# A change to a kernel

A Trainium2 kernel in raw Bass. Each change is traced through the code before it is run; then its result is given, and at the end why.

## The inputs

From the reference program:

~~~python
D_MODEL = 1024
BATCH = 1
SEQ = 512
DEPTH = 2
N_MEM = 256
EPS = 1e-6
SC_WIDTH = D_MODEL // 2
SC_GROUPS = 8
CONV_K = 3
POOL_WIDTH = D_MODEL // 2
POOL_WINDOWS = (2, 4, 8, 16)
POOL_GROUP = POOL_WIDTH // len(POOL_WINDOWS)
EVEN_IN = 3 * SC_WIDTH + POOL_WIDTH
EVEN_MIX = SC_WIDTH + POOL_WIDTH
ML_HEADS = 4
ML_HEAD_DIM = 128
ML_WIDTH = ML_HEADS * ML_HEAD_DIM
ML_CHUNK = 64
MLA_HEADS = 8
QK_NOPE = 64
QK_ROPE = 32
V_DIM = 64
Q_LORA = 384
KV_LORA = 256
MLA_WIDTH = MLA_HEADS * V_DIM
Q_BLOCK = 128
ROPE_THETA = 10000.0
ODD_SIZES = (ML_WIDTH, ML_WIDTH, ML_WIDTH, ML_WIDTH, 2 * ML_HEADS, Q_LORA, KV_LORA, QK_ROPE)
ODD_SPLIT = tuple(int(v) for v in np.cumsum(ODD_SIZES)[:-1])
ODD_IN = sum(ODD_SIZES)
ODD_MIX = ML_WIDTH + MLA_WIDTH
XA_HEADS = 4
XA_HEAD_DIM = 128
XA_WIDTH = XA_HEADS * XA_HEAD_DIM
FFN_HIDDEN = ((8 * D_MODEL + 3 * 256 - 1) // (3 * 256)) * 256
N_EVEN = (DEPTH + 1) // 2
N_ODD = DEPTH // 2
D_MIX = D_MODEL
N_DIRS = 2
DN_HEADS = 4
DN_DK = 128
def setup_inputs(seed=0):
    out = dict(first_inputs(seed))
    for name, value in second_inputs(seed + 1).items():
        if name != "x":
            out[name + "_2"] = value
    return out
def setup_inputs(seed=0):
    import zlib
    import numpy as np
    out = dict(_drawn_inputs(seed))
    spreads = {}
    factors = {'norm_xattn_g': 4.639,
     'mem_norm_g': 3.179,
     'od_q_norm_g': 8.0,
     'od_kv_norm_g': 6.548,
     'ffn1_norm_2': 3.444,
     'dn_norm_2': 19.439,
     'hy_f_freq_2': 8.0,
     'hy_norm_2': 13.217,
     'ffn2_norm_2': 5.882,
     'final_norm_2': 8.42}
    for name, (base, spread) in spreads.items():
        noise = np.random.default_rng([zlib.crc32(name.encode()), seed]).standard_normal(out[name].shape)
        drawn = base * np.exp(spread * noise) if base else spread * noise
        out[name] = __import__('jax').numpy.asarray(drawn.astype(out[name].dtype))
    for name, factor in factors.items():
        out[name] = (out[name] * factor).astype(out[name].dtype)
    return out
~~~

## The kernel

This version passes the check below. Parts that the changes do not touch are left out, as marked.

~~~python
from contextlib import ExitStack
import numpy as np
import concourse.bass as bass
from concourse import mybir
ALU = mybir.AluOpType
ACT = mybir.ActivationFunctionType
AX = mybir.AxisListType
F32 = mybir.dt.float32
F32R = mybir.dt.float32r
P = 128
S = 512
TC = S // P
D = 1024
# ... lines 14 to 19 left out
EVEN_ORDER = [3, 2, 1, 0]
# ... lines 21 to 33 left out
        self.src, self.c0 = src, c0
# ... lines 35 to 39 left out
        self.nb, self.kc, self.upb, self.bpu = nb, kc, upb, bpu
# ... lines 41 to 51 left out
def linear(name, nblocks, kc, upb=1, bpu=1, out="fm", **kw):
# ... lines 53 to 179 left out
def units_plain(w, kc=None):
    kc = w.shape[0] // P
# ... lines 182 to 192 left out
def pack_weights(t, stages):
    even = [c * P for c in EVEN_ORDER]
    units = []
    for st in stages:
# ... lines 197 to 205 left out
        elif n == "ev_out":
            rows = t["ev_w_out"][0].reshape(2, 4, P, D)[:, EVEN_ORDER]
# ... lines 208 to 266 left out
    at, out = 0, {}
# ... lines 268 to 288 left out
    out, at = {}, 0
# ... lines 290 to 322 left out
    at, where = 0, {}
# ... lines 324 to 350 left out
def const_columns():
    ident = np.eye(P, dtype=np.float32)
# ... lines 353 to 367 left out
    at, where = 0, {}
# ... lines 369 to 372 left out
def build(nc, wall, xT, memT, params, consts, pos, poolw, params2, consts2, feats, decays, mats, filters, out):
# ... lines 374 to 379 left out
    with ctx:
        top = [(nc.sbuf_base + 255) // 256 * 256]
        def place(name, shape, dt=F32, at=None):
            size = 4 * int(np.prod(shape[1:]))
            size = (size + 31) // 32 * 32
            where = top[0] if at is None else at
            if at is None:
                top[0] += size
            assert where + size <= nc.sbuf_usable_end, (name, where + size, nc.sbuf_usable_end)
            return nc.alloc_sbuf_tensor_at(name, shape, dt, offset=where)
        def arena(start):
            at = [start]
            def put(name, shape, dt=F32):
                t = place(name, shape, dt, at=at[0])
                at[0] += (4 * int(np.prod(shape[1:])) + 31) // 32 * 32
                return t
            put.at = at
            return put
        def sem(name):
            return ctx.enter_context(nc.semaphore(name))
# ... lines 400 to 404 left out
        raw_at = top[0]
# ... lines 406 to 411 left out
        CON = place("CON", [P, n_const])
        ONES = place("ONES", [P, P])
        EPSC = place("EPSC", [P, 1])
        T = place("T", [P, 2, S])
# ... lines 416 to 420 left out
        put = arena(low)
        HIDH = put("HIDH", [P, KF, S], F32R)
        HIDL = put("HIDL", [P, KF, S], F32R)
        put = arena(low)
# ... lines 425 to 440 left out
        put = arena(low)
# ... lines 442 to 447 left out
        put = arena(low)
# ... lines 449 to 461 left out
        put = arena(put.at[0] - 4 * (2 + 4 + 8 + 8) * S)
# ... lines 463 to 473 left out
        ident = CON[:, ccol["ident"][0]:ccol["ident"][0] + P]
# ... lines 475 to 488 left out
        ACC = ctx.enter_context(nc.psum_tensor("ACC", [P, 4, S], F32))
        MIX = ctx.enter_context(nc.psum_tensor("MIX", [P, 4, S], F32))
# ... lines 491 to 589 left out
        dn_qe = sem("dn_qe")
        dn_at = sem("dn_at")
        dn_zero = sem("dn_zero")
# ... lines 593 to 600 stand in the diff
        dn_y = sem("dn_y")
        dn_yc = sem("dn_yc")
        dn_t = sem("dn_t")
# ... lines 604 to 626 left out
        kf_sp = sem("kf_sp")
        kf_ev = sem("kf_ev")
# ... lines 629 to 641 left out
        def periods(eng, st, body):
# ... lines 643 to 647 left out
            if hi - lo > 2 and not unrolled(st):
                with eng.Fori(lo, hi) as i:
# ... lines 650 to 655 left out
        class Steps:
            def __init__(self, eng, s):
                self.eng, self.sem, self.n = eng, s, 0
            def __call__(self, ins):
                self.n = self.n + 1
                ins.then_inc(self.sem, 1)
                self.eng.wait_ge(self.sem, self.n)
# ... lines 663 to 680 left out
        def unit_columns(n, add, st):
            if isinstance(add, int):
                return P * unit_tiles[n + add]
# ... lines 684 to 694 stand in the diff
            return MIX[:, 2, :] if h < 3 else ACC[:, 3 if after_cells % 2 == 0 else 0, :]
        def bank_order(st, n):
            turned = n % 2 and hyena_out[st.layer].b0 % 2
# ... lines 698 to 713 left out
        put = arena(low)
# ... lines 715 to 734 left out
        put = arena(hh_at)
        AT = put("AT", [P, 4, 2, TC, P])
        XIT = put("XIT", [P, 2, 4 * TC, P])
        put = arena(raw_at)
        XI = put("XI", [P, 2, 4 * TC, P])
        WT = place("WT", [P, 4, 2, TC, P], at=put.at[0])
        BG = put("BG", [P, 32, 32])
        BA = put("BA", [P, 32, 32])
        BX = put("BX", [P, 32, 32])
# ... lines 744 to 753 stand in the diff
        INV = place("INV", [P, 2, 2, 2, 256], at=e1_at)
        KS = place("KS", [P, 2, 4, S], at=e1_at + 4 * 4 * S)
# ... lines 756 to 758 left out
        ZT = place("ZT", [P, 4, S], at=raw_at + 4 * 16 * S)
# ... lines 760 to 762 left out
        FS0 = place("FS0", [P, 2, 4, S], at=hl_at)
        FS1 = place("FS1", [P, 4, S], at=raw_at + 4 * 4 * S)
        FS1A = place("FS1A", [P, 2, S], at=raw_at + 4 * (8 + 6) * S)
        FS1B = place("FS1B", [P, 2, S], at=raw_at + 4 * (8 + 8 + 2) * S)
        FWK = place("FWK", [P, 2, 2, 2, 256], at=raw_at + 4 * (8 + 8 + 4) * S)
        KR = [place(f"KR{o}", [P, 2, 4, S], at=(x_at, raw_at)[o]) for o in range(2)]
        x_kept = nc.dram_tensor("x_kept", (P, KD, S), F32).ap()
        spectra = nc.dram_tensor("spectra", (2, P, 2, 4, S), F32).ap()
        PT2 = place("PT2", [P, 4, S], at=hh_at + 4 * 4 * S)
        YT = place("YT", [P, 4, S], at=hl_at + 4 * 4 * S)
        FEAT = place("FEAT", [33, S], at=(nc.sbuf_usable_end - 4 * S) // 32 * 32)
        DEST.update({"DQ": DQ, "DZ": DZ, "HY": HY})
        for n, (at, w) in pcol2.items():
# ... lines 776 to 779 left out
        def _(sp):
            sp.dma_start(PAR[:], params).then_inc(par_landed, 16)
            sp.dma_start(RAW[0][:, 0:8 * P], wall[0:1, :, 0:8 * P]).then_inc(half_landed, 16)
            sp.dma_start(X[:, 0:2, :], xT[:, 0:2, :]).then_inc(x_landed[0], 16)
            sp.dma_start(RAW[0][:, 8 * P:], wall[0:1, :, 8 * P:]).then_inc(w_landed[0], 16)
            sp.dma_start(X[:, 2:4, :], xT[:, 2:4, :]).then_inc(x_landed[1], 16)
            sp.dma_start(X[:, 4:8, :], xT[:, 4:8, :]).then_inc(x_landed[2], 16)
            def load(st, i, j):
# ... lines 788 to 790 left out
                if not (isinstance(i, int) and n + add < 2):
                    sp.wait_ge(w_hi, n + add - 1)
                    sp.wait_ge(w_lo, n + add - 1)
                cols = unit_tiles[n] * P
                sp.dma_start(RAW[n % 2][:, 0:cols], wall[bass.ds(n + add, 1), :, 0:cols])\
                    .then_inc(w_landed[n % 2], 16)
            for st in stages:
                if st.kind == "delta":
                    L = st.layer
                    for h in range(4):
                        sp.wait_ge(dn_at, 4 * L + h + 1)
                        for b in range(4):
                            rows = slice(32 * b, 32 * b + 32)
                            for d in range(2):
                                sp.dma_start(blocks_in.rearrange("(d b h c) r x -> d b h r c x", d=2, b=4, h=4)[d, b, h],
                                             DT[rows, h, d, :, rows]).then_inc(blocks_sent, 16)
# ... lines 807 to 819 stand in the diff
                    periods(sp, st, lambda i: [load(st, i, j) for j in range(len(in_period(st, i)) * st.upb // st.bpu)])
            for k in range(KD // 2):
                sp.wait_ge(out_ready, k + 1)
                sp.dma_start(out[:, 2 * k:2 * k + 2, :], X[:, 2 * k:2 * k + 2, :]).then_inc(out_done, 16)
            sp.wait_ge(out_done, 16 * KD // 2)
        @block.gpsimd
        def _(pool):
# ... lines 827 to 831 left out
            for st in stages:
# ... lines 833 to 838 left out
                    pool.dma_start(CON2[:], consts2).then_inc(side_landed, 16)
                if st.kind == "delta":
                    l = st.layer
# ... lines 842 to 850 stand in the diff
                        pool.tensor_tensor(E1[:, h, :], E1[:, h, :], DQ[:, h, :], ALU.mult).then_inc(dn_qe, 1)
                        pool.wait_ge(dn_kq, 4 * l + h + 1)
                        pool.wait_ge(dn_qe, 8 * l + 2 * h + 1)
                        pool.tensor_tensor(DQ[:, h, :], DQ[:, h, :], T[:, h % 2, :], ALU.mult).then_inc(dn_qe, 1)
                    for n in range(8):
# ... lines 856 to 862 stand in the diff
                    for i in range(2):
                        pool.wait_ge(kf_out[i], 64 * (l + 1))
                    pool.dma_start(KR[0][:], spectra[0]).then_inc(kf_back[0], 16)
                    pool.wait_ge(dn_t, 12 * (l + 1))
                    pool.dma_start(FWK[:].rearrange("p a b c d -> p (a b c d)"), mats[:, 0:2048]).then_inc(hy_m, 16)
# ... lines 868 to 892 left out
        def _(pe):
# ... lines 894 to 897 left out
            def keep_clock(bank, n):
                for _ in range(n):
                    pe.matmul(bank[:, 0:P], ONES[:], ONES[:], start=True, stop=True)
            def pe_linear(st):
# ... lines 902 to 904 left out
                def period(i):
# ... lines 906 to 913 left out
                    for j in in_period(st, i):
# ... lines 915 to 922 left out
                        for q in range(st.upb):
# ... lines 924 to 935 left out
                            if isinstance(i, int) and i == j == q == 0:
                                keep_clock(ACC[:, 2 * pair, :], BRIDGE.get(st.name, 0))
# ... lines 938 to 1016 left out
            def joined_opening(st, norm):
                def products(j, ms, ks):
                    bank, slot = 2 * ((st.b0 + j) % 2), (st.u0 + j) % 2
# ... lines 1020 to 1040 left out
            def cells_opening(st):
                cell = st.hall - 4
                def products(j, ms, ks):
                    bank, slot = 2 * ((st.b0 + j) % 2), (st.u0 + j) % 2
# ... lines 1045 to 1146 left out
            def pe_xattn(st):
# ... lines 1148 to 1157 left out
                def turn(h):
# ... lines 1159 to 1161 left out
                    for mc in range(MC):
                        for tc in range(TC):
                            mm = pe.transpose(MIX[:, mc, tc * P:tc * P + P],
                                              XP[:, h % 2, tc, mc * P:mc * P + P], ident)
# ... lines 1166 to 1186 left out
            def pe_prep(st):
                L = st.layer
                if st.step == 2:
# ... lines 1190 to 1196 left out
                    for tc in range(TC):
                        mm = pe.transpose(MIX[:, 3, 16 * tc:16 * tc + 16], DZ[0:16, 4, tc * P:tc * P + P], ident[0:16, 0:16])
# ... lines 1199 to 1213 left out
            def pe_delta(st):
# ... lines 1215 to 1218 left out
                def sums_of_g(h):
                    to = ACC[:, 0:2] if h % 2 == 0 else MIX[:, 2:4]
# ... lines 1221 to 1223 left out
                    for d in range(2):
                        for c in range(TC):
                            mm = pe.matmul(to[:, d, c * P:c * P + P], g8[:, c, 4 * d + h:4 * d + h + 1].to_broadcast([P, P]),
                                           tri if d == 0 else triT, start=True, stop=True)
                    mm.then_inc(dn_gb, 1)
                def products(h):
                    if h:
                        pe.wait_ge(dn_at, 4 * L + h)
                    for c in range(TC):
                        cs = slice(c * P, c * P + P)
                        mm = pe.matmul(ACC[:, 2 + c // 2, 256 * (c % 2):256 * (c % 2) + 256], DQ[:, 4 + h, cs],
                                       DQ[:, h:h + 5:4, cs], start=True, stop=True)
                    mm.then_inc(dn_kq, 1)
                def turn(h):
# ... lines 1238 to 1241 left out
                    for c in range(TC):
                        pe.transpose(MIX[:, 0, c * P:c * P + P], DQ[:, 4 + h, c * P:c * P + P], ident)
                        mm = pe.transpose(MIX[:, 1, c * P:c * P + P], DQ[:, 8 + h, c * P:c * P + P], ident)
                    mm.then_inc(dn_tok, 1)
                def joined(d, lev):
                    w = (32, 64)[lev]
                    return [(slice(o + w * d, o + w * d + w), slice(o + w - w * d, o + 2 * w - w * d)) for o in ((0, 64), (0,))[lev]]
                def columns(c, rows):
                    return slice(c * P + rows.start, c * P + rows.stop)
# ... lines 1251 to 1257 stand in the diff
                    else:
                        pe.wait_ge(dn_tc, 12 * L + 6 * p + a + 3)
                    for c in range(TC):
                        for d in range(2):
                            for near, far in joined(d, lev):
                                mm = pe.matmul(ACC[far, 2 * a + d, columns(c, near)], DT[near, h, d, c, far], XI[near, d, TC * h + c, near],
                                               start=True, stop=True)
                    mm.then_inc(dn_y, 1)
                def right(p, a, lev):
# ... lines 1267 to 1276 stand in the diff
                    h = 2 * p + a
                    if lev == 0:
                        pe.wait_ge(dn_tc, 12 * L + 6 * p + a + 1)
# ... lines 1280 to 1286 stand in the diff
                    h = 2 * p + a
                    pe.wait_ge(dn_tc, 12 * L + 6 * p + 4 + a + 1)
                    pe.wait_ge(dn_kgd, 4 * L + h + 1)
                    for d in range(2):
                        for c in range(TC):
                            mm = pe.matmul(ACC[:, 2 * a + d, c * P:c * P + P], KG[:, a, d, c, :], XIT[:, d, TC * h + c, :], start=True, stop=True)
                    mm.then_inc(dn_uw, 1)
                def values(p, s):
# ... lines 1295 to 1298 left out
                    for d in range(2):
                        for a in range(2):
                            h, b = 2 * p + a, 2 * d + a
                            mm = pe.matmul(MIX[:, 0, b * P:b * P + P], XIT[:, d, TC * h + at[d], :], DQ[:, 8 + h, at[d] * P:at[d] * P + P],
# ... lines 1303 to 1322 left out
                def output(p, s):
# ... lines 1324 to 1326 left out
                    if s:
                        for d in range(2):
                            for a in range(2):
                                h, b, cs = 2 * p + a, 2 * d + a, slice(at[d] * P, at[d] * P + P)
                                qe = E1[:, h, cs] if d == 0 else DQ[:, h, cs]
                                pe.matmul(MIX[:, 2 + a, cs], ST[:, (s - 1) % 2, b, :], qe, start=False, stop=False, skip_group_check=True)
                    pe.wait_ge(dn_ub, 8 * L + 4 * p + s + 1)
                    for d in range(2):
                        for a in range(2):
                            h, b, cs = 2 * p + a, 2 * d + a, slice(at[d] * P, at[d] * P + P)
                            mm = pe.matmul(MIX[:, 2 + a, cs], UB[:, b, :], AT[:, h, d, at[d], :], start=(s == 0 and d == 0),
# ... lines 1338 to 1340 left out
                def filters_made(o, q):
                    p, kc = q // 2, q % 2
                    bank = (ACC[:, 0:2], MIX[:, 2:4], MIX[:, 0:2], ACC[:, 2:4])[q]
# ... lines 1344 to 1351 left out
                        pe.wait_ge(dn_at, 4 * L + 4)
                    first = 1 + p + 2 * P * kc
# ... lines 1354 to 1373 stand in the diff
                products(0)
                sums_of_g(2)
# ... lines 1376 to 1386 left out
                for q in (1, 2, 3):
                    filters_made(0, q)
# ... lines 1389 to 1403 stand in the diff
                right_turned(0, 1, 0)
                left(0, 0, 1)
# ... lines 1406 to 1408 left out
                right(0, 1, 1)
                right_turned(0, 1, 1)
# ... lines 1411 to 1416 stand in the diff
                left(1, 1, 0)
                output(0, 0)
# ... lines 1419 to 1438 left out
                def head_squares(p, to):
                    for a in range(2):
# ... lines 1441 to 1443 left out
                        for tc in range(TC):
                            mm = pe.matmul(to[:, 4 * a + tc:4 * a + tc + 1], src[:, tc * P:tc * P + P], ONES[:, 0:1], start=True, stop=True)
# ... lines 1446 to 1451 left out
                def signal_turned(half):
                    for q in (2 * half, 2 * half + 1):
                        p, kc = q // 2, q % 2
                        for m in range(4):
                            first = p + 2 * P * kc
                            mm = pe.transpose(ACC[:, q, m * P:m * P + P], HY[:, m, first:first + 2 * P - 1:2], ident)
                    mm.then_inc(hy_zt, 1)
                def signal_spectrum(fc, p, css):
                    bank = (ACC, MIX)[fc]
                    for cs in css:
                        for kc in range(2):
                            mm = pe.matmul(bank[:, 2 * cs + p, :], FWK[:, cs, p, kc, fc * P:fc * P + P], ZT[:, 2 * p + kc, :],
# ... lines 1464 to 1491 left out
            def pe_net(st):
                n = 3 * st.layer + st.step
                if st.step == 0:
                    pe.wait_ge(side_landed, net_in(st.layer))
                    rhs, rows = FEAT[:], 33
                else:
                    pe.wait_ge(hy_sin, n)
                    rhs, rows = T[0:64, 1, :], 64
                pe.matmul(MIX[0:64, 1, :], WMLP[0:rows, 64 * st.step:64 * st.step + 64], rhs, start=True, stop=True)\
                    .then_inc(hy_lin, 1)
            def pe_hyena(st):
                L = st.layer
                def next_spectrum(n):
                    for m in range(4):
                        pe.wait_ge(hy_z, 8 * L + m + 1)
                        for q in (2, 3, 0, 1):
                            first = q // 2 + 2 * P * (q % 2)
                            mm = pe.transpose(MIX[:, q, m * P:m * P + P], HY[:, m, first:first + 2 * P - 1:2], ident)
                            if m == 3 and q % 2:
                                mm.then_inc(hy_zt, 1)
                    for fc, bank in ((0, ACC), (1, MIX)):
                        for p in (1, 0):
                            pe.wait_ge(hy_ztc, 4 * L + 4 if fc else 4 * L + 4 - p)
                            for cs in range(2):
                                for kc in range(2):
                                    mm = pe.matmul(bank[:, 2 * cs + p, :], FWK[:, cs, p, kc, fc * P:fc * P + P],
                                                   ZT[:, 2 * p + kc, :], start=(kc == 0), stop=(kc == 1))
                            mm.then_inc((hy_sp, hy_so)[p], 1)
                def inverse(n):
                    for fc in range(2):
                        if fc:
                            pe.wait_ge(hy_spd, 2 * n + fc + 1)
                            keep_clock(MIX[:, 0, :], 8)
# ... lines 1525 to 1538 left out
            def pe_mla(st):
# ... lines 1540 to 1542 left out
                def scores(h):
# ... lines 1544 to 1551 left out
                    for tc in (3, 2, 0, 1):
# ... lines 1553 to 1555 left out
                        to = causal_scores(h)[tc]
# ... lines 1557 to 1571 left out
                def output(h):
# ... lines 1573 to 1575 left out
                    rows = slice(64 * (h % 2), 64 * (h % 2) + 64)
# ... lines 1577 to 1590 left out
            def pe_mlstm(st):
# ... lines 1592 to 1606 left out
                def sums(h):
                    pe.wait_ge(ml_sw, h + 1)
                    to = head_sums(h)
# ... lines 1610 to 1631 left out
            def head_squares(h):
                pe.wait_ge(ml_usq, h + 1)
                to = head_sums(h)
# ... lines 1635 to 1650 left out
        def _(act):
            step = Steps(act, act_step)
            def split_hi(n, add, i, st=None):
# ... lines 1654 to 1659 left out
                act.activation(WH[n % 2][:, 0:cols], RAW[n % 2][:, 0:cols], ACT.Copy).then_inc(w_hi, 1)
            def act_linear(st):
                def period(i):
                    for j in in_period(st, i):
# ... lines 1664 to 1709 left out
                        if st.out == "nope":
                            act.wait_ge(unit_done, done_after(st, i, j))
                            dst = DEST[st.dest][0:64, 4 * j:4 * j + 4, :].rearrange("p (m e) n -> p m e n", e=2)
                            act.activation(dst[:, :, 1, :], ACC[64:128, 2 * pair:2 * pair + 2, :], ACT.Copy).then_inc(nope_copied, 1)
# ... lines 1714 to 1729 left out
                        if st.out == "even" and j == 0:
# ... lines 1731 to 1733 left out
                            act.activation(EV_GC[:], ACC[:, 2 * pair, :], ACT.Copy).then_inc(ev_gc, 1)
# ... lines 1735 to 1739 left out
            def hi_chunks(h0, dests, width=S, first=0):
                for c, d in list(enumerate(dests))[first:]:
                    act.wait_ge(t_ready, h0 + c + 1)
                    act.activation(HH[:, d, 0:width], T[:, (h0 + c) % 2, 0:width], ACT.Copy).then_inc(h_hi, 1)
            def late_hi(st, first, end):
# ... lines 1745 to 1751 left out
                for c in range(first, end):
# ... lines 1753 to 1756 left out
                    if st.b0 == 0 and c == 2:
                        act.wait_ge(w_landed[0], 16)
                        act.activation(WH[0][:, 8 * P:], RAW[0][:, 8 * P:], ACT.Copy).then_inc(w_hi, 1)
                    act.activation(HH[:, slot_of(st, c), :], X[:, c, :], ACT.Copy, scale=gain_of(st, c)).then_inc(h_hi, 1)
# ... lines 1761 to 1813 left out
            def act_even(st):
                act.wait_ge(unit_done, st.u0)
                for c in range(4):
                    act.wait_ge(block_done, st.b0 - 6 + 2 * c)
                    act.activation(HH[:, c, :], EV_YA[:, c, :], ACT.Copy).then_inc(h_hi, 1)
# ... lines 1819 to 1841 left out
            def copy_turned(st, h):
# ... lines 1843 to 1846 left out
                act.activation(XPT[:, h % 2, :, :], MIX[:, 0:2, :], ACT.Copy).then_inc(xs_copied, 1)
            def act_mem(st):
                act.wait_ge(mem_dve, 3)
                for c in range(KD):
                    act.wait_ge(slot_free, 7 * st.freed_by.nth_free + c // 2 + 1)
                    act.activation(mem_part(HH, c), MEM[:, c, :], ACT.Copy, scale=par(st.gain, c)).then_inc(h_hi, 1)
# ... lines 1853 to 1866 left out
            def act_latent(st):
                act.wait_ge(unit_done, st.next_unit)
                act.wait_ge(norm_done, st.plain + 1)
                for c in range(5):
                    act.activation(HH[:, c, :], OZ[:, c, :], ACT.Copy).then_inc(h_hi, 1)
# ... lines 1872 to 1914 left out
            def act_delta(st):
# ... lines 1916 to 1927 left out
                def copy_tokens(h):
# ... lines 1929 to 1931 left out
                    act.activation(DQ[:, 4 + h:9 + h:4, :], MIX[:, 0:2, :], ACT.Copy).then_inc(dn_kv, 1)
                def grown_keys(p, a):
                    h = 2 * p + a
                    act.wait_ge(dn_kv, 4 * L + h + 1)
                    act.wait_ge(blocks_solved, L + 1)
                    if p:
                        act.wait_ge(dn_uw, 4 * L + a + 1)
                    for d in range(2):
                        for c in range(TC):
                            k = act.activation(KG[:, a, d, c, :], DQ[:, 4 + h, c * P:c * P + P], ACT.Copy, scale=EG[:, d, c, h:h + 1])
# ... lines 1942 to 1948 stand in the diff
                                   scale=-1.0).then_inc(dn_wt, 1)
                def copy_values(p, s):
# ... lines 1951 to 1955 left out
                    act.activation(SQ[:, 0, :], MIX[:, 0, :], ACT.Copy).then_inc(dn_ub, 1)
                def copy_out(p):
                    act.wait_ge(dn_o, 2 * L + p + 1)
                    for a in range(2):
                        act.activation(DQ[:, 8 + 2 * p + a, :], MIX[:, 2 + a, :], ACT.Copy).then_inc(dn_oc, 1)
                def keep_spectrum(o, fc):
                    act.wait_ge(kf_sp, 4 * L + 2 * o + fc + 1)
                    for i in range(2):
                        if o or fc:
                            act.wait_ge(kf_out[i], 64 * L + 16 * (2 * o + fc))
                        act.activation((SQ, T)[i][:], (ACC, MIX)[fc][:, 2 * i:2 * i + 2, :], ACT.Copy).then_inc(kf_ev, 1)
# ... lines 1967 to 1971 left out
                act.wait_ge(dn_qe, 8 * L + 8)
                keep_spectrum(0, 0)
# ... lines 1974 to 1985 stand in the diff
                copy_keys(0, 0)
                copy_keys(0, 1)
# ... lines 1988 to 2002 left out
                def head_hi(h):
                    act.wait_ge(t_ready, st.h0 + h + 1)
                    act.activation(HH[:, h, :], DQ[:, 8 + h, :], ACT.Copy).then_inc(h_hi, 1)
                def copy_signal(half):
                    act.wait_ge(hy_zt, 4 * L + 2 - half)
                    act.activation(ZT[:, 2 * half:2 * half + 2, :], ACC[:, 2 * half:2 * half + 2, :], ACT.Copy).then_inc(hy_ztc, 1)
# ... lines 2009 to 2034 left out
            def act_hyena(st):
                L = st.layer
                for o in range(2):
                    n = 2 * L + o
                    if o:
                        for half in (1, 0):
                            act.wait_ge(hy_zt, 4 * L + 4 - half)
                            act.activation(ZT[:, 2 * half:2 * half + 2, :], MIX[:, 2 * half:2 * half + 2, :], ACT.Copy).then_inc(hy_ztc, 1)
                    for fc, bank in ((0, ACC), (1, MIX)):
# ... lines 2044 to 2046 left out
                        for cs in range(2):
                            odd = act.activation(T[:, cs, :], bank[:, 2 * cs + 1, :], ACT.Copy)
# ... lines 2049 to 2057 left out
            def key_roped():
                act.wait_ge(rope_done, 1)
                act.activation(KM[64:96, :, :], SQ[0:32, 0, :].unsqueeze(1).to_broadcast([32, 8, S]), ACT.Copy).then_inc(rope_act, 1)
            def query_roped(m):
                act.wait_ge(rope_done, m + 2)
                for j in range(4):
                    a = act.activation(QM[64:96, 4 * m + j, :], QR[32 * j:32 * j + 32, m, :], ACT.Copy)
                a.then_inc(rope_act, 1)
            def act_mla(st):
                act.wait_ge(ml_columns, 1)
                act.activation(LA[:].rearrange("p a b -> p (a b)"), MIX[:, 3, 0:16], ACT.Copy)
# ... lines 2069 to 2090 left out
            def copy_causal(h, part):
# ... lines 2092 to 2095 left out
                act.activation(MPT[:, at:at + (512, 512, 256)[part]], MIX[:, (0, 1, 0)[part], 0:(512, 512, 256)[part]], ACT.Copy)\
# ... lines 2097 to 2129 left out
            act.activation(WH[0][:, 0:8 * P], RAW[0][:, 0:8 * P], ACT.Copy).then_inc(half_hi, 1)
# ... lines 2131 to 2135 left out
        def _(v):
# ... lines 2137 to 2142 left out
            def dve_linear(st):
# ... lines 2144 to 2157 left out
                def period(i):
                    if not (st.opens and isinstance(i, int) and i == 0) and not unrolled(st):
                        step.n = i * per + n0
                    for j in in_period(st, i):
# ... lines 2162 to 2201 left out
                        if st.out in ("conv5", "conv3"):
# ... lines 2203 to 2210 left out
                            for k in taps:
                                for m in range(2):
                                    ch = i * 4 + (2 * (st.first + j) + m)
                                    sh = k - mid
                                    to = slice(max(0, -sh), S - max(0, sh))
# ... lines 2216 to 2696 left out
            def dve_delta(st):
# ... lines 2698 to 2714 left out
                def decayed_filters(o, q):
                    bank = (ACC[:, 0:2], MIX[:, 2:4], MIX[:, 0:2], ACC[:, 2:4])[q]
                    v.wait_ge(kf_f, 8 * L + 4 * o + q + 1)
                    if o == 0:
                        v.tensor_tensor(FS0[:, :, q, :], bank, DEC[:, q:q + 1, :].to_broadcast([P, 2, S]), ALU.mult).then_inc(kf_fd, 1)
                    else:
                        v.tensor_tensor(FS1[:, q, :], bank[:, 0, :], DEC[:, q, :], ALU.mult)
# ... lines 2722 to 2728 stand in the diff
                        tmp = BT[:, 0:m * n].rearrange("p (m n) -> p m n", m=m)
                        step(v.tensor_tensor(tmp, BA[:, j + 1:32, j:j + 1].to_broadcast([P, m, n]),
                                             BX[:, j:j + 1, 0:n].to_broadcast([P, m, n]), ALU.mult))
                        done = v.tensor_tensor(BX[:, j + 1:32, 0:n], BX[:, j + 1:32, 0:n], tmp, ALU.subtract)
# ... lines 2733 to 2745 stand in the diff
                def keep_right(p, a):
                    v.wait_ge(dn_t, 12 * L + 6 * p + a + 1)
                    h = 2 * p + a
                    for o in (0, 64):
                        corner(XI, a, h, 0, slice(o + 32, o + 64), slice(o, o + 32))
                        k = corner(XI, a, h, 1, slice(o, o + 32), slice(o + 32, o + 64))
                    k.then_inc(dn_tc, 1)
                def keep_turned(p, a):
                    v.wait_ge(dn_t, 12 * L + 6 * p + 2 + a + 1)
                    h = 2 * p + a
                    for o in (0, 64):
                        corner(XIT, a, h, 0, slice(o, o + 32), slice(o + 32, o + 64))
                        k = corner(XIT, a, h, 1, slice(o + 32, o + 64), slice(o, o + 32))
                    k.then_inc(dn_tc, 1)
                def keep_last(p, a):
                    v.wait_ge(dn_t, 12 * L + 6 * p + 4 + a + 1)
                    h = 2 * p + a
                    corner(XIT, a, h, 0, slice(0, 64), slice(64, 128))
                    corner(XIT, a, h, 1, slice(64, 128), slice(0, 64)).then_inc(dn_tc, 1)
                four = lambda ap: ap.rearrange("p (d a n) -> p d a n", d=2, a=2)
                spread = lambda k, p, s: GT[:, k, :, s, 2 * p:2 * p + 2].unsqueeze(3).to_broadcast([P, 2, 2, P])
                pairs = lambda ap: ap.rearrange("p (d a) n -> p d a n", d=2)
                def decayed_values(p, s):
# ... lines 2769 to 2772 left out
                    v.tensor_tensor(pairs(UBE), four(MIX[:, 0, :]), spread(9, p, s), ALU.mult).then_inc(dn_ube, 1)
# ... lines 2774 to 2794 left out
                for q in range(4):
                    decayed_filters(0, q)
# ... lines 2797 to 2802 stand in the diff
                keep_turned(0, 0)
                keep_turned(0, 1)
# ... lines 2805 to 2819 left out
                def norm_sums(p, sums):
                    w = slice(8 * p, 8 * p + 8)
# ... lines 2822 to 2824 left out
                def norm_scale(p):
                    w = slice(8 * p, 8 * p + 8)
# ... lines 2827 to 2884 left out
            def dve_hyena(st):
                L = st.layer
                def combine(n, fc):
                    bank = (ACC, MIX)[fc]
                    v.wait_ge(hy_odd, 2 * n + fc + 1)
                    v.wait_ge(hy_sp, 2 * n + fc + 1)
                    v.tensor_tensor(ZS[:, fc, 0:4:2, :], bank[:, 0:4:2, :], T[:], ALU.add)
                    v.tensor_tensor(ZS[:, fc, 1:4:2, :], bank[:, 0:4:2, :], T[:], ALU.subtract).then_inc(hy_spd, 1)
                    v.wait_ge(hy_spd, 2 * n + fc + 1)
                def multiply(n, fc):
                    for half in range(2):
                        first = P * bank_order(st, n)[2 * half]
                        cols = slice(first, first + 2 * P)
# ... lines 2898 to 2969 left out
~~~

## The check

Each version is built for the chip and then run in the instruction-level simulator with its race detector on. The run must end, and the outputs must be finite and agree with the reference within bounds. A version can fail by a data race, a semaphore race, a deadlock, NaN or inf, wrong values, a read of memory that it has not written, or a refusal by the build. The simulator fills memory that was never written with NaN and refuses most reads of bytes that still belong to an earlier tile. The race detector takes semaphore waits and drains, with what follows from them, as order. Queue order serves between TensorE's matmuls and transposes, except in the row-tile case below; on another engine it does not order a compute instruction's write after an earlier compute instruction's read, whatever the distance. It also counts as data races, when nothing orders them, two engines on one PSUM bank and 32-partition quadrant, reads included; two matmuls from different row tiles of one tiling mode into one bank and quadrant; and two Pool instructions in which different Q7 cores both read or both write the same 16 partitions, the cores being counted from each operand's start partition. A wait on an engine's compute instruction covers its earlier compute instructions. Most reads of SBUF or PSUM bytes last written under another tensor's name are refused, padding included.

## Change 1, to the kernel above

~~~diff
--- before.py
+++ after.py
@@ -593,8 +593,10 @@
         blocks_sent = sem("blocks_sent")
         blocks_landed = sem("blocks_landed")
         blocks_solved = sem("blocks_solved")
-        solved_sent = sem("solved_sent")
-        solved_landed = [sem(f"solved_landed{i}") for i in range(2)]
+        solved_turned = sem("solved_turned")
+        xi_fwd = sem("xi_fwd")
+        xi_bwd = sem("xi_bwd")
+        kf_half = sem("kf_half")
         slot_free = sem("slot_free")
         xo_even = sem("xo_even")
         dn_xt = sem("dn_xt")
@@ -684,11 +686,11 @@
             return P * max(unit_tiles[n:min(st.u0 + st.nu + 2, n_units):2 * st.upb])
         nope_blocks = [b for st in stages if st.out == "nope" for b in (st.b0, st.b0 + 1)]
         unrolled = lambda st: st.out == "even" or st.name in ("od_rest", "kv_nope", "kv_v")
-        def blocks_back(eng, p, d):
-            for b in range(4):
-                rows = slice(32 * b, 32 * b + 32)
-                src = blocks_out.rearrange("(d b p m) r x -> d b p r m x", d=2, b=4, p=2)[d, b, p]
-                eng.dma_start((XI, XIT)[d][rows, d, 8 * p:8 * p + 8, rows], src).then_inc(solved_landed[p], 16)
+        def solved_rows(q, b, d):
+            return ACC[32 * q:32 * q + 32, 2 + d, :].rearrange("p (g b m) -> p m g b", g=8, b=4)[:, :, :, b]
+        def solved_home(q, b, d):
+            rows = slice(32 * b, 32 * b + 32)
+            return (XIT, XI)[d][rows, d, :, 32 * b + q:32 * b + 32:4]
         def cell_columns(k, heads):
             return (LN[:, k, :] if k else LN0[:]).rearrange("p (c h) -> p c h", c=TC)[:, :, heads[0]:heads[-1] + 1]
         def head_sums(h):
@@ -744,10 +746,9 @@
         put = arena(put.at[0] + 4 * 1024)
         BT = place("BT", [P, 1024], at=put.at[0])
         KG = put("KG", [P, 2, 2, TC, P])
-        YS = put("YS", [P, 2, 2, TC, P])
+        YS = [place("YS0", [P, 2, 2, TC, P], at=raw_at + 4 * 4096), put("YS1", [P, 2, 2, TC, P])]
         assert put.at[0] <= mem_at
         blocks_in = nc.dram_tensor("blocks_in", (P, 32, 32), F32).ap()
-        blocks_out = nc.dram_tensor("blocks_out", (P, 32, 32), F32).ap()
         put = arena(hy_low)
         ZS = put("ZS", [P, 2, 4, S])
         e1_at = hy_low + 4 * (12 + 5) * S
@@ -807,13 +808,6 @@
                     sp.wait_ge(blocks_sent, 512 * (L + 1))
                     sp.dma_start(BG[0:64], blocks_in[0:64]).then_inc(blocks_landed, 16)
                     sp.dma_start(BA[64:128], blocks_in[64:128]).then_inc(blocks_landed, 16)
-                    sp.wait_ge(blocks_solved, L + 1)
-                    sp.dma_start(blocks_out, BX[:]).then_inc(solved_sent, 16)
-                    sp.wait_ge(solved_sent, 16 * (L + 1))
-                    sp.wait_ge(dn_zero, 3 * L + 3)
-                    blocks_back(sp, 0, 0)
-                    blocks_back(sp, 1, 0)
-                    blocks_back(sp, 1, 1)
                 if st.kind == "hyena":
                     sp.wait_ge(kf_k, 2 * st.layer + 2)
                 if st.kind == "linear":
@@ -842,9 +836,8 @@
                     pool.wait_ge(block_done, st.b0)
                     pool.dma_start(FWK[:].rearrange("p a b c d -> p (a b c d)"), mats[:, 0:2048]).then_inc(kf_fwd, 16)
                     pool.wait_ge(kf_grown, 2 * l + 2)
-                    pool.memset(BX[:], 0.0)
-                    pool.memset(XI[:, 0], 0.0).then_inc(dn_zero, 1)
-                    pool.wait_ge(dn_zero, 3 * l + 1)
+                    pool.memset(BX[:], 0.0).then_inc(dn_zero, 1)
+                    pool.wait_ge(dn_zero, 4 * l + 1)
                     pool.memset(BX[:].rearrange("p r x -> p (r x)")[:, 0:1024:33], 1.0).then_inc(dn_zero, 1)
                     for h in range(4):
                         pool.wait_ge(dn_e1, 4 * l + h + 1)
@@ -856,7 +849,10 @@
                         o, fc, i = n // 4, n // 2 % 2, n % 2
                         if n == 4:
                             pool.wait_ge(kf_sp, 4 * l + 2)
-                            pool.memset(XIT[:, 1], 0.0).then_inc(dn_zero, 1)
+                            pool.memset(XIT[:, 0], 0.0).then_inc(dn_zero, 1)
+                        if n == 6:
+                            pool.wait_ge(kf_half, l + 1)
+                            pool.memset(XI[:, 1], 0.0).then_inc(dn_zero, 1)
                         pool.wait_ge(kf_ev, 8 * l + n + 1)
                         pool.dma_start(spectra[o, :, fc, 2 * i:2 * i + 2], (SQ, T)[i][:]).then_inc(kf_out[i], 16)
                     pool.wait_ge(kf_fd, 8 * l + 8)
@@ -1251,7 +1247,10 @@
                 def left(p, a, lev):
                     h = 2 * p + a
                     if lev == 0:
-                        pe.wait_ge(dn_xt, 4 * L + h + 1)
+                        pe.wait_ge(dn_xt, 8 * L + 4 * p + a + 1)
+                        pe.wait_ge(xi_bwd, L + 1)
+                        if a:
+                            pe.wait_ge(xi_fwd, L + 1)
                         pe.wait_ge(dn_at, 4 * L + h + 1)
                         if p:
                             pe.wait_ge(dn_wt, 4 * L + h - 1)
@@ -1267,10 +1266,11 @@
                     h = 2 * p + a
                     pe.wait_ge(dn_yc, 8 * L + 4 * p + 2 * lev + a + 1)
                     if lev == 0:
+                        pe.wait_ge(dn_xt, 8 * L + 4 * p + a + 3)
                         for c in range(TC):
                             for d in range(2):
                                 for near, far in joined(d, lev):
-                                    mm = pe.matmul(ACC[far, 2 * a + d, columns(c, near)], XIT[far, d, TC * h + c, far], YS[far, a, d, c, near],
+                                    mm = pe.matmul(ACC[far, 2 * a + d, columns(c, near)], XIT[far, d, TC * h + c, far], YS[p][far, a, d, c, near],
                                                    start=True, stop=True)
                         mm.then_inc(dn_t, 1)
                 def right_turned(p, a, lev):
@@ -1280,7 +1280,7 @@
                     for c in range(TC):
                         for d in range(2):
                             for near, far in joined(d, lev):
-                                mm = pe.matmul(ACC[near, 2 * a + d, columns(c, far)], YS[far, a, d, c, near], XIT[far, d, TC * h + c, far],
+                                mm = pe.matmul(ACC[near, 2 * a + d, columns(c, far)], YS[p][far, a, d, c, near], XIT[far, d, TC * h + c, far],
                                                start=True, stop=True)
                     mm.then_inc(dn_t, 1)
                 def keys_solved(p, a):
@@ -1354,20 +1354,32 @@
                     for k in range(2):
                         mm = pe.matmul(bank[:, k, :], HD[:, first:first + 2 * P - 1:2], WF[:, o, k, :], start=True, stop=True)
                     mm.then_inc(kf_f, 1)
+                def spectrum_part(o, fc, cs, p):
+                    bank = (ACC, MIX)[fc]
+                    for kc in range(2):
+                        q = 2 * p + kc
+                        src = FS0[:, cs, q, :] if o == 0 else FS1[:, q, :] if cs == 0 else (FS1A, FS1B)[q // 2][:, q % 2, :]
+                        mm = pe.matmul(bank[:, 2 * cs + p, :], FWK[:, cs, p, kc, fc * P:fc * P + P], src,
+                                       start=(kc == 0), stop=(kc == 1))
+                    return mm
                 def filter_spectrum(o, fc):
-                    bank = (ACC, MIX)[fc]
                     if o == 0:
                         pe.wait_ge(kf_fd, 8 * L + 8)
                     else:
                         pe.wait_ge(kf_ev, 8 * L + 2 + 2 * fc)
                     for cs in range(2):
                         for p in range(2):
-                            for kc in range(2):
-                                q = 2 * p + kc
-                                src = FS0[:, cs, q, :] if o == 0 else FS1[:, q, :] if cs == 0 else (FS1A, FS1B)[q // 2][:, q % 2, :]
-                                mm = pe.matmul(bank[:, 2 * cs + p, :], FWK[:, cs, p, kc, fc * P:fc * P + P], src,
-                                               start=(kc == 0), stop=(kc == 1))
+                            mm = spectrum_part(o, fc, cs, p)
                     mm.then_inc(kf_sp, 1)
+                def turn_solved():
+                    pe.wait_ge(blocks_solved, L + 1)
+                    pe.wait_ge(kf_ev, 8 * L + 6)
+                    for g in range(8):
+                        for d in range(2):
+                            held = slice(64 * d, 64 * d + 64)
+                            four = BX[held, 4 * g:4 * g + 4, :].rearrange("p r x -> p (r x)")
+                            mm = pe.matmul(ACC[:, 2 + d, 64 * g:64 * g + 64], four, ident[held, held], start=True, stop=True)
+                    mm.then_inc(solved_turned, 1)
                 sums_of_g(0)
                 sums_of_g(1)
                 turn(0)
@@ -1389,15 +1401,17 @@
                 for q in range(4):
                     filters_made(1, q)
                 pe.wait_ge(kf_fwd, 16 * (L + 1))
-                for o in range(2):
-                    for fc in range(2):
-                        filter_spectrum(o, fc)
-                pe.wait_ge(kf_ev, 8 * L + 6)
-                keep_clock(ACC[:, 0, :], 12)
+                filter_spectrum(0, 0)
+                filter_spectrum(0, 1)
+                filter_spectrum(1, 0)
+                pe.wait_ge(kf_ev, 8 * L + 4)
+                spectrum_part(1, 1, 0, 0)
+                spectrum_part(1, 1, 0, 1).then_inc(kf_half, 1)
+                turn_solved()
+                spectrum_part(1, 1, 1, 0)
                 left(0, 0, 0)
                 left(0, 1, 0)
-                pe.wait_ge(kf_ev, 8 * L + 8)
-                keep_clock(MIX[:, 0, :], 10)
+                spectrum_part(1, 1, 1, 1).then_inc(kf_sp, 1)
                 right(0, 0, 0)
                 right(0, 1, 0)
                 right_turned(0, 0, 0)
@@ -1411,6 +1425,7 @@
                 keys_solved(0, 0)
                 keys_solved(0, 1)
                 pe.wait_ge(dn_qe, 8 * L + 8)
+                pe.wait_ge(kf_ev, 8 * L + 8)
                 values(0, 0)
                 left(1, 0, 0)
                 update(0, 0)
@@ -1942,7 +1957,7 @@
                     k.then_inc(dn_kgd, 1)
                 def copy_left(p, a, lev):
                     act.wait_ge(dn_y, 8 * L + 4 * p + 2 * lev + a + 1)
-                    act.activation(YS[:, a].rearrange("p d c n -> p d (c n)"), ACC[:, 2 * a:2 * a + 2, :], ACT.Copy).then_inc(dn_yc, 1)
+                    act.activation(YS[p][:, a].rearrange("p d c n -> p d (c n)"), ACC[:, 2 * a:2 * a + 2, :], ACT.Copy).then_inc(dn_yc, 1)
                 def copy_keys(p, a):
                     act.wait_ge(dn_uw, 4 * L + 2 * p + a + 1)
                     act.activation(WT[:, 2 * p + a].rearrange("p d c n -> p d (c n)"), ACC[:, 2 * a:2 * a + 2, :], ACT.Copy,
@@ -1974,12 +1989,15 @@
                 keep_spectrum(0, 1)
                 keep_spectrum(1, 0)
                 grown_keys(0, 0)
-                act.wait_ge(dn_zero, 3 * L + 3)
-                act.wait_ge(solved_sent, 16 * (L + 1))
-                blocks_back(act, 0, 1)
-                keep_spectrum(1, 1)
+                act.wait_ge(dn_zero, 4 * L + 4)
+                act.wait_ge(solved_turned, L + 1)
+                for q in range(4):
+                    for b in range(4):
+                        k = act.activation(solved_home(q, b, 1), solved_rows(q, b, 1), ACT.Copy)
+                k.then_inc(xi_bwd, 1)
                 copy_left(0, 0, 0)
                 copy_left(0, 1, 0)
+                keep_spectrum(1, 1)
                 grown_keys(0, 1)
                 copy_left(0, 0, 1)
                 copy_left(0, 1, 1)
@@ -2722,7 +2740,7 @@
                         v.tensor_tensor((FS1A, FS1B)[q // 2][:, q % 2, :], bank[:, 1, :], DEC[:, q, :], ALU.mult).then_inc(kf_fd, 1)
                 def solve_blocks():
                     v.wait_ge(blocks_landed, 32 * (L + 1))
-                    v.wait_ge(dn_zero, 3 * L + 2)
+                    v.wait_ge(dn_zero, 4 * L + 2)
                     step(v.tensor_copy(BA[0:64], BG[0:64].rearrange("p r x -> p x r")))
                     for j in range(31):
                         m, n = 31 - j, j + 1
@@ -2733,13 +2751,21 @@
                         if j < 30:
                             step(done)
                     done.then_inc(blocks_solved, 1)
+                def solved_forward():
+                    v.wait_ge(solved_turned, L + 1)
+                    v.wait_ge(dn_zero, 4 * L + 3)
+                    for q in range(4):
+                        for b in range(4):
+                            k = v.tensor_copy(solved_home(q, b, 0), solved_rows(q, b, 0))
+                    k.then_inc(xi_fwd, 1)
+                    v.wait_ge(xi_fwd, L + 1)
                 def turn_blocks(p):
-                    v.wait_ge(solved_landed[p], 128 * (L + 1))
-                    v.wait_ge(kf_sp, 4 * L + 4)
-                    for h in (2 * p, 2 * p + 1):
-                        m = slice(TC * h, TC * h + TC)
-                        v.transpose(XIT[:, 0, m].rearrange("p c n -> p (c n)"), XI[:, 0, m].rearrange("p c n -> p (c n)"))
-                        v.transpose(XI[:, 1, m].rearrange("p c n -> p (c n)"), XIT[:, 1, m].rearrange("p c n -> p (c n)")).then_inc(dn_xt, 1)
+                    for d, to, of in ((0, XI, XIT), (1, XIT, XI)):
+                        if d:
+                            v.wait_ge(xi_bwd, L + 1)
+                        for h in (2 * p, 2 * p + 1):
+                            m = slice(TC * h, TC * h + TC)
+                            v.transpose(to[:, d, m].rearrange("p c n -> p (c n)"), of[:, d, m].rearrange("p c n -> p (c n)")).then_inc(dn_xt, 1)
                 def corner(tile, a, h, d, rows, cols):
                     return v.tensor_scalar(tile[rows, d, TC * h:TC * h + TC, cols],
                                            ACC[rows, 2 * a + d, :].rearrange("p (c n) -> p c n", c=TC)[:, :, cols], -1.0, None, ALU.mult)
@@ -2797,6 +2823,7 @@
                 for q in range(4):
                     decayed_filters(1, q)
                 solve_blocks()
+                solved_forward()
                 turn_blocks(0)
                 keep_right(0, 0)
                 keep_right(0, 1)
~~~

### Trace

1. The hunks, in order.
 - Semaphores: `solved_sent` and two `solved_landed` go; `solved_turned`, `xi_fwd`, `xi_bwd`, `kf_half` come.
 - `blocks_back` is replaced by the views `solved_rows` (ACC banks 2 and 3) and `solved_home` (XIT for d=0, XI for d=1).
 - `YS` splits into YS0 at `raw_at + 4 * 4096` and YS1 at the old place; DRAM `blocks_out` goes.
 - SP: the store and load-back of solved blocks go.
 - Pool: zeroes XIT[:,0] and XI[:,1] instead of XI[:,0] and XIT[:,1]; `dn_zero` counts 4 per layer.
 - PE: `left` and `right` get new `dn_xt`, `xi_*` waits; `YS[p]`; `spectrum_part`, `turn_solved`; new order; `kf_ev` 8L+8 moves to before `values(0, 0)`.
 - ACT: `YS[p]`, sixteen copies to XI[:,1], `keep_spectrum(1, 1)` later.
 - DVE: `solved_forward`, new `turn_blocks`, `dn_zero` constants.

2. Does the PE turn deliver the right elements? BX partition is 64d+16b+m. `four` is BX[held, 4g:4g+4, :], 64 by 128, and column 32q+x is row r=4g+q, element x. The product with the identity puts BX[64d+16b+m, 4g+q, x] at ACC[32q+x, 2+d, 64g+16b+m]. `solved_rows(q,b,d)` reads "(g b m)" with 8·4·16 = 512 and yields [32 x, 16 m, 8 g]. `solved_home` writes row 32b+x, column 32b+q+4g; for q=3 the columns 3,7,..,31 are 8. So XIT[:,0] and XI[:,1] hold the block with x on partitions. The removed DMA put r on partitions in XI[:,0] and XIT[:,1], and the new 32×32 transposes produce exactly those two. Both pairs match the old contents.

3. Legality. Both operands of the matmul start at partition 64d and have 64 rows; the moving part is 64 columns; each output lies inside a bank. The copies move 32 partitions from start 32q to start 32b, with two free dims and fp32. `start=True` at each g clears bits and no data, as the Trainium skill's PSUM page says, so earlier g columns survive. Row tile 0 writes only bank 2 and row tile 64 only bank 3, so no two row tiles meet in a bank.

4. Addresses in words from `raw_at`: XI 0–4096, WT 4096–8192, BG 4096–5120, BA 5120–6144, BX 6144–7168, BT 8192–9216, KG 8192–10240, YS1 10240–12288. YS0 is 4096–6144. FS1 is 2048–4096, which is XI[:,1]; FS1A 7168–8192; FS1B 9216–10240; FWK 10240–12288, which is YS1.

5. Could YS0 overwrite BA or BG while the solver reads? `copy_left(0,0,0)` waits `dn_y`, from `left`, which waits `dn_xt` 8L+1; that DVE increment follows `solve_blocks`. Closed by `dn_xt`.

6. Could WT overwrite YS0 early? WT[:,0] is YS0[:,0]. `copy_keys(0,0)` waits `dn_uw`; `keys_solved(0,0)` waits `dn_tc` 12L+5, from `keep_last(0,0)` after `dn_t` 12L+5, the last right turn of a=0. `keys_solved(0,1)` does the same for a=1. For p=1 the copies go to YS1, so WT[:,0:2] survives. Each slice is rewritten whole before it is read under its name.

7. YS1 over FWK: `spectrum_part(1,1,1,1)` is the last FWK read and increments `kf_sp` to 4L+4. ACT waits it in `keep_spectrum(1, 1)` before any p=1 copy. Pool reloads FWK only after `dn_t` 12(l+1), after the last YS1 read. KG[:,1] over FS1B: `grown_keys(0,1)` still follows `keep_spectrum(1, 1)`. KG[:,0] over BT: `blocks_solved` is waited.

8. XI[:,1] over FS1: FS1 serves o=1, cs=0 only. `filter_spectrum(1,0)` and the parts (1,1,0,0), (1,1,0,1) read it, then `kf_half` rises. Pool waits `kf_half` l+1 before its memset, ACT waits `dn_zero` 4L+4 before writing. The remaining parts have cs=1 and read FS1A and FS1B. For XIT[:,0], Pool waits `kf_sp` 4l+2. The value of `hl_at` is left out; if FS0 lies there, both o=0 spectra have read it by then, and the filter products and decays are complete through `kf_fd` 8L+8.

9. PSUM. ACC is read by `keep_spectrum(1,0)`, raising `kf_ev` to 8L+5 and 8L+6; `turn_solved` waits 8L+6. DVE then reads bank 2 and ACT bank 3, while PE writes MIX bank 2. `left(0,0,0)` uses ACC banks 0 and 1. `left(0,1,0)` overwrites 2 and 3 after `xi_bwd` and, under `if a`, `xi_fwd`, so both readers are finished, and the different row tiling is ordered by the same waits. MIX for (1,1) is written after `kf_ev` 8L+4. Bank MIX 2 or 3 may be read by `keep_spectrum(1,1)` later; the printed PE calls until `values(0, 0)` touch ACC only, and `values` now waits 8L+8. Three PE lines there are left out.

10. `dn_xt`: each `turn_blocks(p)` gives four increments: XI[:,0] for h=2p and 2p+1, then XIT[:,1] for the same heads. `left(0,0,0)` waits 8L+1, `left(0,1,0)` 8L+2, `right` 8L+3 and 8L+4; p=1 waits 5, 6 and 7, 8. `left` needs XI[:,1] too: `xi_bwd`. `right` needs XIT[:,0]: DVE's earlier copies, covered by any `dn_xt`. `right_turned` follows `right`. The `turn_blocks(1)` call is left out.

11. DVE with itself: the transposes read XIT[:,0] after `v.wait_ge(xi_fwd, L + 1)`. Could `keep_right` write XI[:,1] corners while the second transpose reads? It waits `dn_t`, from `right`, which waited `dn_xt` 8L+a+3, the completion of that transpose; the d=0 transpose is covered too. `keep_turned` on XIT is later still. Whole XI[:,0] and XIT[:,1] are written by the transposes, zeros included, so the dropped memsets leave no hole.

12. `dn_zero`: BX zero 4l+1, diagonal 4l+2, XIT 4l+3, XI 4l+4. DVE waits 4L+2 and 4L+3, ACT 4L+4, Pool 4l+1. All agree, for L=1 as 5 to 8.

13. Deadlock? Pool at n=6 needs `kf_half`, which needs only `kf_ev` 8L+4. `turn_solved` needs `blocks_solved` and 8L+6, both upstream of ACT's new waits. ACT copies, then DVE transposes, then `left`, `copy_left`, the last spectrum part, `keep_spectrum(1,1)`; PE issues that part without waiting for `dn_yc`. Its `kf_out` need is 64L+48, met by n=4 and 5. No cycle.

14. SP loses its waits and reaches the hyena stage sooner; `kf_k` 2L+2 still stands before the next loads, and its increment is left out. The semaphore count rises by one against the 256 on the core, of which some are reserved; the total cannot be formed. BX stays readable until `copy_keys(1,0)` writes WT[:,2], long after `solved_turned`.

15. Weighing: no fault found. The riskiest new access is Pool's memset of XI[:,1] over FS1 in the middle of the last spectrum, closed by `pool.wait_ge(kf_half, l + 1)`; next is `left(0,1,0)` over the turned banks, closed by `xi_fwd` and `xi_bwd`. What is left of the risk lies in omitted lines. The forecast is that the version passes.

Verdict before the run: it passes the check (chance of passing: 85 in 100).

### Result

The version passed the check.

## Why change 1 passed

A near version was refused by the build:

~~~text
AssertionError: matmul: the stationary operand (lhsT) lowers to [[1024, 64], [1, 4], [32, 32]], which must be a [K, M] pattern with exactly one free dimension (got 3 dims including the partition dim); slice or rearrange lhsT so its free dims merge (the compiler back end: "RHS AP can only have one free dimension")
  line 886, in build: @block.tensor
  line 1658, in _: {"linear": pe_linear, "norm": pe_norm, "rms": pe_norm, "mem": lambda st: None, "latent": lambda st: None,
  line 1406, in pe_delta: turn_solved()
  line 1377, in turn_solved: mm = pe.matmul(ACC[:, 2 + d, 64 * g:64 * g + 64], four, ident[held, held], start=True, stop=True)
~~~

From that version to this one (the hunks that bear on the fault; 6 others are left out):

~~~diff
--- before.py
+++ after.py
@@ -687,9 +687,9 @@
         nope_blocks = [b for st in stages if st.out == "nope" for b in (st.b0, st.b0 + 1)]
         unrolled = lambda st: st.out == "even" or st.name in ("od_rest", "kv_nope", "kv_v")
-        def solved_rows(q, b):
-            return ACC[32 * q:32 * q + 32, 2:4, :].rearrange("p d (g b m) -> p d m g b", g=8, b=4)[:, :, :, :, b]
-        def solved_home(q, b):
+        def solved_rows(q, b, d):
+            return ACC[32 * q:32 * q + 32, 2 + d, :].rearrange("p (g b m) -> p m g b", g=8, b=4)[:, :, :, b]
+        def solved_home(q, b, d):
             rows = slice(32 * b, 32 * b + 32)
-            return XI[rows, :, :, 32 * b + q:32 * b + 32:4]
+            return (XIT, XI)[d][rows, d, :, 32 * b + q:32 * b + 32:4]
         def cell_columns(k, heads):
             return (LN[:, k, :] if k else LN0[:]).rearrange("p (c h) -> p c h", c=TC)[:, :, heads[0]:heads[-1] + 1]
@@ -1374,5 +1378,5 @@
                         for d in range(2):
                             held = slice(64 * d, 64 * d + 64)
-                            four = BX[held, :, 4 * g:4 * g + 4].rearrange("p r q -> p q r") if d == 0 else BX[held, 4 * g:4 * g + 4, :]
+                            four = BX[held, 4 * g:4 * g + 4, :].rearrange("p r x -> p (r x)")
                             mm = pe.matmul(ACC[:, 2 + d, 64 * g:64 * g + 64], four, ident[held, held], start=True, stop=True)
                     mm.then_inc(solved_turned, 1)
@@ -2750,16 +2754,17 @@
                 def solved_forward():
                     v.wait_ge(solved_turned, L + 1)
-                    v.wait_ge(dn_zero, 3 * L + 3)
-                    for q in (0, 1):
+                    v.wait_ge(dn_zero, 4 * L + 3)
+                    for q in range(4):
                         for b in range(4):
-                            k = v.tensor_copy(solved_home(q, b), solved_rows(q, b))
+                            k = v.tensor_copy(solved_home(q, b, 0), solved_rows(q, b, 0))
                     k.then_inc(xi_fwd, 1)
                     v.wait_ge(xi_fwd, L + 1)
                 def turn_blocks(p):
-                    v.wait_ge(xi_bwd, L + 1)
-                    for h in (2 * p, 2 * p + 1):
-                        m = slice(TC * h, TC * h + TC)
-                        v.transpose(XIT[:, 0, m].rearrange("p c n -> p (c n)"), XI[:, 0, m].rearrange("p c n -> p (c n)"))
-                        v.transpose(XIT[:, 1, m].rearrange("p c n -> p (c n)"), XI[:, 1, m].rearrange("p c n -> p (c n)")).then_inc(dn_xt, 1)
+                    for d, to, of in ((0, XI, XIT), (1, XIT, XI)):
+                        if d:
+                            v.wait_ge(xi_bwd, L + 1)
+                        for h in (2 * p, 2 * p + 1):
+                            m = slice(TC * h, TC * h + TC)
+                            v.transpose(to[:, d, m].rearrange("p c n -> p (c n)"), of[:, d, m].rearrange("p c n -> p (c n)")).then_inc(dn_xt, 1)
                 def corner(tile, a, h, d, rows, cols):
                     return v.tensor_scalar(tile[rows, d, TC * h:TC * h + TC, cols],
~~~

The place most easily broken is the stationary operand of `turn_solved`. The builder's rule, given in the near version's message, is that lhsT must be a [K, M] pattern with exactly one free dimension.

For d=0 the near version passed `BX[held, :, 4 * g:4 * g + 4].rearrange("p r q -> p q r")`: 64 partitions, then q with step 1 and count 4, then r with step 32 and count 32. That is the printed `[[1024, 64], [1, 4], [32, 32]]`, and two such free dimensions cannot merge.

The passing line takes `BX[held, 4 * g:4 * g + 4, :].rearrange("p r x -> p (r x)")` for both directions: four whole rows of 32, 128 adjacent elements, one free dimension.

The price is that x, not r, now lands on the PSUM partitions in direction 0 as well. So `(XIT, XI)[d]` sends that half to XIT[:,0], and `turn_blocks` makes XI[:,0] from it with `(0, XI, XIT)`, while direction 1 goes from XI[:,1] to XIT[:,1]. The transposes overwrite XI[:,0] and XIT[:,1] whole, so Pool's zeroing falls on XIT[:,0] and XI[:,1].

On a chip. No chip run of this version is shown, and a pass in the simulator leaves that open.

The trace in hindsight. The forecast was right. Step 2 decided the values: it flattened the operand to "64 by 128" and followed each element home. Step 3 checked legality through start partitions, rows and the moving columns, but never stated the one-free-dimension rule on which the near version broke; the contiguous form it had traced satisfies that rule. The addresses of step 4, the counts of `dn_xt`, `dn_zero` and `kf_out`, and the rise of one semaphore recount correctly. Step 8 was conditional on the left-out `hl_at`, step 9 on three left-out PE lines, step 10 on the left-out `turn_blocks(1)` call, and step 14 on the left-out `kf_k` increment and total semaphore count; the pass settles these doubts for the check.

To carry over. When a new TensorE matmul or turn takes a sliced multi-dimensional tile as its stationary operand, write out its steps and counts and confirm that the free dims merge into one. If the order of dims was changed to make them merge, trace which index lands on the partitions and which buffer each later transpose reads.
